# A change to a kernel

A Trainium2 kernel in raw Bass. Each change is traced through the code before it is run; then its result is given, and at the end why.

## The inputs

From the reference program:

~~~python
D_MODEL = 1024
BATCH = 1
SEQ = 256
DEPTH = 1
N_MIXERS = 2
EPS = 1e-6
ATT_Q_HEADS = 16
ATT_KV_HEADS = 4
ATT_GROUP = ATT_Q_HEADS // ATT_KV_HEADS
ATT_HEAD_DIM = 64
WINDOW = 128
ATT_BLOCK = 128
REL_BUCKETS = 32
REL_MAX_DIST = 128
RET_HEADS = 4
RET_QK_DIM = D_MODEL // RET_HEADS
RET_V_DIM = 2 * RET_QK_DIM
RET_CHUNK = 128
ROPE_BASE = 10000.0
FFN_HIDDEN = -(-8 * D_MODEL // (3 * 256)) * 256
DEPTH_2 = 2
GRID_W = 64
CTX_LEN = 256
LN_EPS = 1e-5
HEAD_DIM = 64
N_HEADS_A = D_MODEL // (2 * HEAD_DIM)
V_DIM = 2 * HEAD_DIM
QK_W = N_HEADS_A * 2 * HEAD_DIM
V_W = N_HEADS_A * V_DIM
ATTN_OUT = V_W
ATTN_SCALE = HEAD_DIM ** -0.5
Q_BLOCK = 128
ROPE_AXIS_PAIRS = HEAD_DIM // 4
CHUNK = 128
SGU_GROUPS = 4
SGU_W = D_MODEL // 2
SGU_GC = SGU_W // SGU_GROUPS
AB_IN = 2 * QK_W + V_W + 2 * SGU_W
AB_OUT = ATTN_OUT + SGU_W
AB_SPLITS = [QK_W, 2 * QK_W, 2 * QK_W + V_W, 2 * QK_W + V_W + SGU_W]
POOL_WINDOWS = (2, 4, 8, 16)
N_POOL_GROUPS = len(POOL_WINDOWS)
P_HEADS = 8
def setup_inputs(seed=0):
    out = dict(first_inputs(seed))
    for name, value in second_inputs(seed + 1).items():
        if name != "x":
            out[name + "_2"] = value
    return out
def setup_inputs(seed=0):
    import zlib
    import numpy as np
    out = dict(_drawn_inputs(seed))
    spreads = {}
    factors = {'att_sink': 64.0,
     'mix_norm_pre': 3.535,
     'mix_norm_post': 2.702,
     'ffn_norm_post': 3.246,
     'ada_b_2': 2.995,
     'diff_lam_2': 5.476,
     'diff_norm_g_2': 23.652,
     'sgu_ln_g_2': 22.225,
     'sgu_ln_b_2': 45.488,
     'sgu_b_2': 7.431,
     'pool_scale_2': 4.878}
    for name, (base, spread) in spreads.items():
        noise = np.random.default_rng([zlib.crc32(name.encode()), seed]).standard_normal(out[name].shape)
        drawn = base * np.exp(spread * noise) if base else spread * noise
        out[name] = __import__('jax').numpy.asarray(drawn.astype(out[name].dtype))
    for name, factor in factors.items():
        out[name] = (out[name] * factor).astype(out[name].dtype)
    return out
~~~

## The kernel

This version passes the check below. Parts that the changes do not touch are left out, as marked.

~~~python
from contextlib import ExitStack
import numpy as np
import concourse.bass as bass
from concourse import mybir
F32 = mybir.dt.float32
F32R = mybir.dt.float32r
U32 = mybir.dt.uint32
I32 = mybir.dt.int32
ALU = mybir.AluOpType
ACT = mybir.ActivationFunctionType
X = mybir.AxisListType.X
D = 1024
EPS = 1e-6
LN_EPS = 1e-5
ALPHA = 4.0 ** 0.25
HID = 2816
NEG = -1e30
QKV, WO, FI, FO, IN, AO, END = 0, 6, 10, 32, 43, 59, 65
QKV_ORDER = [0, 1, 4, 5, 2, 3]
WIN_ORDER = [0, 4, 8, 1, 5, 9, 2, 6, 10, 3, 7, 11, 14, 15, 12, 13]
AO_ORDER = [0, 1, 2, 4, 5, 3]
MOD_SLICE = [0, 1, 2, 3, 3, 4, 5, 6, 7, 8]
RING = list(range(2, 11)) + [13, 14, 15]
EARLY = {0: [7, 8, 9, 10], 1: [9, 10, 6, 13]}
class Once:
    def __init__(self, e):
        self.e, self.seen = e, {}
    def wait_ge(self, sem, value):
        if self.seen.get(id(sem), 0) < value:
            self.e.wait_ge(sem, value)
            self.seen[id(sem)] = value
def vada(m):
    return m + 1 + min(max(m - 23, 0), 8)
def quarters(n):
    return 8 if IN <= n < AO and 4 <= WIN_ORDER[n - IN] < 12 else 4
def make_plan():
    plan = []
    P = lambda *t: plan.append(t)
    turn = [0]
    def bank(rot):
        turn[0] += 1
        return rot[turn[0] % len(rot)]
    def ada(*ms):
        for m in ms:
            P("lda", m)
            P("ada", m)
    def gemm(n, *banks):
        for q in range(quarters(n)):
            P("gq", n, q, *banks)
    def split(n):
        P("split", n, 0)
        P("split", n, 1)
    def mod(s, b):
        P("modp", s, b)
        P("mod", s, b)
    def xt(i, c, b):
        P("xp", i, c, b)
        P("xt", i, c, b)
        if c:
            P("xl", i, c - 1)
        if c == 7:
            P("xl", i, c)
    def row(w, h, b):
        if h == 0:
            P("rowv", w)
        else:
            P("rowp", w, h - 1, b)
            P("rowa", w, h - 1, b)
    low, first = (0, 1, 2), (0, 1, 2, 4, 5, 6, 7, 3)
    P("init")
    P("rms", 0)
    P("normed", 0)
    for c in range(8):
        if c < 7:
            P("xp", 0, c, first[c])
    ada(*range(6))
    P("bias")
    P("be")
    ada(6)
    P("small2")
    ada(7)
    P("ldw", 0)
    P("split", 0, 0)
    P("split", 0, 1)
    mod(0, 3)
    P("xp", 0, 7, 3)
    P("ldw", 1)
    P("g", 1)
    for c in range(8):
        P("xt", 0, c, first[c])
        if c:
            P("xl", 0, c - 1)
    P("xl", 0, 7)
    split(1)
    for n in range(3):
        P("ldw", n + 2)
        ada(8 + 2 * n)
        gemm(n, n)
        P("evac", n)
        split(n + 2)
        ada(9 + 2 * n)
    P("ldw", 5)
    for q in range(2):
        P("gq", 3, q, 4)
    fill = {0: [(3, 2), (3, 3)], 1: [(4, 0), (4, 1)], 2: [(4, 2), (4, 3)], 3: [(5, 0), (5, 1)], 4: [(5, 2), (5, 3)]}
    fill |= {9 + 4 * i + q: [(WO + i, q)] for i in range(3) for q in range(4)}
    halves = {1: (5, 0), 2: (5, 1), 3: (6, 0), 4: (6, 1), 5: (7, 0), 6: (7, 1), 13: (8, 0), 14: (8, 1), 17: (9, 0),
              18: (9, 1), 20: (10, 0), 21: (10, 1)}
    adas = {0: 14, 1: 15} | {m - 9: m for m in range(16, 24)}
    for n in range(22):
        if 0 <= n - 5 < 16:
            P("ao", n - 5)
        if 0 <= n - 4 < 16:
            P("at", n - 4)
        if n == 5:
            P("modp", 1, 7)
        elif n == 17:
            P("modp", 2, 0)
        for k, q in fill.get(n, []):
            P("gq", k, q, *([k if k > 3 else 4] if k < WO else []))
            if k < WO and q == 3:
                P("evac", k)
        if 0 <= n - 2 < 16:
            P("an", n - 2)
        if n in adas:
            ada(adas[n])
        if n in halves:
            if halves[n][0] > 5 and halves[n][1] == 0:
                P("ldw", halves[n][0])
            P("split", *halves[n])
        if 0 <= n - 5 < 16:
            P("aol", n - 5)
        if n == 6:
            P("mod", 1, 7)
        elif n == 18:
            P("mod", 2, 0)
            P("gc")
        if n < 16:
            P("as", n)
        if n >= 19:
            row(0, n - 19, 1)
    P("ldw", FI + 1)
    gemm(WO + 3)
    P("post", 0, 0)
    P("post", 0, 1)
    P("pre")
    P("g", 2)
    for c in range(8):
        xt(1, c, bank(low))
    split(FI + 1)
    at = {2 * k: 24 + k for k in range(8)} | {18: 32, 20: 33}
    for i in range(22):
        n = FI + i
        P("ldw", n + 2)
        if i < 3:
            row(1, i, 3)
        if i in at:
            ada(at[i])
        if i == 16:
            mod(3, 3)
            mod(4, 3)
        gemm(n, bank(low))
        P("evac", n)
        split(n + 2)
    P("s12")
    at = {0: [34], 1: [35], 2: [36], 3: [37], 4: [38], 5: [39], 8: [40, 41], 9: [42]}
    for i in range(11):
        n = FO + i
        P("ldw", n + 2)
        ada(*at.get(i, []))
        if i == 7:
            mod(5, 3)
        gemm(n)
        if i < 10:
            split(n + 2)
    P("post", 1, 0)
    P("post", 1, 1)
    P("ring3")
    P("ldctx")
    P("ldlam")
    for c in range(8):
        xt(2, c, 4 + c % 4)
    split(IN + 1)
    def products():
        group, rope, pend = 0, 0, None
        for i in range(16):
            n, tile = IN + i, WIN_ORDER[i]
            for q in range(quarters(n)):
                b = 6 + group % 2
                P("gq", n, q, b)
                if q in (2, 5) and pend is not None:
                    P("rope2", *pend)
                    pend = None
                if q == 3:
                    P("evac", n, b, rope)
                    if tile < 8:
                        pend = (rope, tile)
                        rope += 1
                    group += 1
                elif q == 7:
                    P("evc", n, b)
                    group += 1
                if q == quarters(n) - 1:
                    P("ldw", n + 2)
                    split(n + 2)
                yield
    steps = iter(range(43, 72))
    mods = {47: 6, 55: 7, 63: 8}
    due = []
    def step(b):
        if len(due) > 1:
            mod(due[0], b)
            due.clear()
        elif due:
            due.append(None)
            return
        m = next(steps, None)
        if m is not None:
            ada(m)
            if m in mods:
                due.append(mods[m])
    def turn_head(h, b):
        P("xp", 4, h, b)
        P("xt", 4, h, b)
        P("xl", 4, h)
    def part(i):
        n = AO + i
        for q in range(4):
            P("gq", n, q)
            yield
            if q == 3 and i < 4:
                P("ldw", n + 2)
                split(n + 2)
    def fillers():
        yield from products()
        for i in range(5):
            yield from part(i)
    g = fillers()
    for k in range(20):
        if k < 8:
            xt(3, k, k % 4)
        if k == 8:
            P("lam")
            P("gn8")
        if k % 5 == 4:
            step(5)
        next(g)
    norms = {(14, 2): 0, (15, 0): 1, (15, 4): 2, (16, 0): 3}
    gates = {(16, 3): 0, (16, 4): 1, (17, 1): 2, (17, 3): 3}
    places = (1, 2, 3, 4, 5, 6, 7, 8, 9, 10, 11, 13)
    units = range(16)
    for n in range(18):
        for k in range(5):
            if k == 0:
                if n - 2 in units:
                    P("do", n - 2)
            elif k == 1:
                if n in units:
                    P("ds", n)
                if n - 2 in units:
                    P("dc", n - 2)
            elif k == 2:
                if n - 1 in units:
                    P("dt", n - 1)
                if n in units:
                    P("dm", n)
                if n > 4 and n % 4 == 1:
                    P("hs", n // 4 - 1)
            elif k == 3:
                if n - 1 in units:
                    P("da", n - 1)
                if n in units:
                    P("de", n)
                if n > 4 and n % 4 == 1:
                    P("hq", n // 4 - 1)
                if n > 5 and n % 4 in (2, 3):
                    turn_head(2 * ((n - 6) // 4) + n % 4 - 2, 4 if n < 14 else 3)
            else:
                if n in units:
                    P("dn", n)
                if n > 4 and n % 4 == 1:
                    P("hs2", n // 4 - 1)
            if (n, k) in norms:
                P("gn", norms[n, k])
            if k == 4 and n != 14 or k == 0 and n in places:
                step(5 if n < 15 else 2)
            if n in (6, 7, 8) and k == 4:
                row(2, n - 6, 5)
            if (n, k) in gates:
                P("gate", gates[n, k], k % 2)
            if (n, k) == (17, 0):
                P("rowv", 3)
            if n == 17 and k in (2, 4):
                row(3, k // 2, k // 2 - 1)
            next(g)
    turn_head(6, 2)
    next(g)
    turn_head(7, 3)
    P("rowv", 4)
    next(g)
    row(4, 1, 0)
    next(g)
    row(4, 2, 1)
    next(g)
    P("fold", 0)
    P("sc", 0)
    for _ in g:
        pass
    for _ in part(5):
        pass
    P("modp", 9, 0)
    high = (4, 5, 6)
    def column(ly, s4, i):
        b = high[(4 * s4 + i) % 3]
        pq, last = ("pq", ly, s4, i, 0, 256), ("pqe", ly, s4, i, 0, 256, b)
        return pq + (0, 4, b), pq + (4, 8, b), last
    def ramp(ly):
        def narrow(lo):
            for i in range(2):
                b = bank(high)
                P("pq", ly, 0, i, lo, lo + 128, 0, 8, b)
                P("pqe", ly, 0, i, lo, lo + 128, b)
        def wide(s4, i):
            plan.extend(column(ly, s4, i))
        narrow(0)
        P("rt", ly, 0, 0, 0)
        P("tt", ly, 1)
        narrow(128)
        P("rt", ly, 0, 0, 1)
        P("rt", ly, 0, 0, 2)
        wide(0, 2)
        for piece in (3, 4, 5):
            P("rt", ly, 0, 0, piece)
        wide(0, 3)
        P("ldq", ly, 6)
        P("ldq", ly, 7)
        P("h", ly, 0)
        P("rt", ly, 0, 1, 0)
        wide(1, 0)
        wide(1, 1)
    def rowsteps(w, b):
        yield [("rowv", w)]
        for q in range(2):
            yield [("rowp", w, q, b)]
            yield [("rowa", w, q, b)]
    def between(ly):
        for t in range(2):
            yield [("x", 2 * (2 * ly) + t)]
        if ly == 0:
            yield [("cols",)]
            for w in (5, 6, 7, 8):
                yield from rowsteps(w, 3)
        else:
            yield from rowsteps(9, 3)
        yield [("ldr", 2 * ly + 1)]
    def behind_peer(t):
        yield [("brn", t)]
        yield from ([], [])
        for half in range(2):
            yield [("btp", t, half)]
            yield [("bte", t, half)]
        yield []
        yield [("x", 2 + t)]
    def pool_in(t, s2, b):
        for q in range(2):
            yield [("pi", t, s2, q, b)]
            yield []
        yield [("pie", t, s2, b)]
    def rest(ly):
        if ly == 0:
            yield [("ldp", 0), ("ldp", 1)]
            yield from behind_peer(0)
            yield from pool_in(0, 0, 4)
        else:
            yield [("frn", 0)]
            yield [("x", 6), ("out", 0)]
    def beside(ly):
        at = [[] for _ in range(256)]
        for head in range(1, 16):
            t, h = divmod(head, 8)
            start, apart = (0, 1) if head == 1 else (16 * head - 20, 3)
            if head > 1:
                at[start - 6].append(("rt", ly, t, h, 0))
            for piece in range(1, 6):
                at[start + apart * (piece - 1)].append(("rt", ly, t, h, piece))
            if t == 0 and h > 2:
                for q in range(2):
                    one, two, copy = column(ly, h // 2, 2 * (h % 2) + q)
                    at[start - (13 if q else 20)].append(one)
                    at[start - (10 if q else 16)].append(two)
                    at[start - (7 if q else 12)].append(copy)
        at[9].append(("h", ly, 1))
        gaps = [j for j in range(49, 128) if j % 16 in (1, 4, 7, 9, 11, 13)]
        for j, what in zip(gaps, between(ly)):
# ... lines 395 to 398 left out
    def experts(ly):
        at = beside(ly)
        for m in range(256):
            n = 256 * ly + m
            P("ga", n)
            P("dot", n)
            P("tail", n)
            plan.extend(at[m])
    for ly in range(2):
        P("rn", ly, 0)
        if ly == 0:
            P("mod", 9, 0)
        P("tt", ly, 0)
        P("rn", ly, 1)
# ... lines 413 to 422 left out
        if ly == 0:
            P("ldp", 2)
            P("ldp", 3)
            def go(steps):
                for what in steps:
                    plan.extend(what)
            P("brn", 1)
            go(pool_in(0, 1, 5))
# ... lines 431 to 436 left out
            for c in range(8):
                P("band", c, bank(low))
            P("ldp", 5)
            for c in range(8):
                P("grp", c, bank(low))
            for i in range(6, 10):
                P("ldp", i)
# ... lines 444 to 450 left out
def tenants(plan):
# ... lines 452 to 455 left out
    for kind, *a in plan:
# ... lines 457 to 474 left out
        else:
            if kind == "ldp" and a[0] < 2:
                ring = "q"
            k = rings[ring][turn[ring] % len(rings[ring])]
            turn[ring] += 1
        own = (k, kind == "ga")
# ... lines 481 to 485 left out
    def __init__(self):
        self.n = 0
    def up(self):
        self.n += 1
        return self.n
NAME = {"xp": 3, "xt": 3, "mod": 2, "modp": 2, "gq": 3, "evac": 2, "rowp": 3, "rowa": 3, "pi": 4, "pie": 3, "band": 2, "grp": 2,
        "btp": 3, "bte": 3, "pqe": 5, "gate": 2}
class Places:
    def __init__(self, plan):
        self.at, count = {}, {}
        self.bank, self.ev, self.rs, self.rn = {}, {}, {}, {}
        self.tt_p, self.tt_a, self.tt_v = {}, {}, {}
        self.last_pq, self.pq_of, self.pqe_for, self.rope_part = {}, {}, {}, {}
# ... lines 499 to 501 left out
        for kind, *a in plan:
# ... lines 503 to 505 left out
            self.at[name] = count[group]
            if kind == "gq" and len(a) > 2:
                self.bank[a[0]] = a[2]
            if kind == "evac":
                n = a[0]
# ... lines 511 to 552 left out
            if kind == "pqe":
                ly, s4, i, lo, hi, b = a
                for t in range(lo // 128, hi // 128):
                    self.pqe_for[ly, t, 2 * s4 + i // 2] = count[kind]
        w = {t: IN + i for i, t in enumerate(WIN_ORDER)}
        self.ev_g, self.ev_u = self.ev[w[15]], [self.ev[w[12]], self.ev[w[13]]]
        self.keys, self.values = [self.evc[w[4 + p]] for p in range(4)], [self.evc[w[8 + p]] for p in range(4)]
    def __call__(self, *name):
        return self.at[name]
    @staticmethod
    def on_dve(kind, t, half):
        return half == 1 and t == (0 if kind == "tt" else 1)
def build(nc, I, out):
    ctx = ExitStack()
    with ctx:
        BASE = 16512
# ... lines 569 to 571 left out
        def at(name, kb, shape, dt=F32):
            return nc.alloc_sbuf_tensor_at(name, shape, dt, offset=BASE + int(kb * 1024))
        small_at = [52 * 1024]
        def sb(name, shape, dt=F32):
            n = 4 * int(np.prod(shape[1:]))
            o = small_at[0]
            small_at[0] += (n + 31) // 32 * 32
            assert small_at[0] <= 60 * 1024
            return nc.alloc_sbuf_tensor_at(name, shape, dt, offset=BASE + o)
        def sem(name):
            return ctx.enter_context(nc.semaphore(name))
        XS = at("XS", 0, [128, 2, D])
        H = at("H", 8, [128, 2, D])
        R = [at(f"R{i}", 16 + 4 * i, [128, D]) for i in range(6)]
        CP = at("CP", 40, [128, 912])
        ident, cosT, sinT = CP[:, 0:128], CP[:, 128:384], CP[:, 384:640]
        rotM, iota, flip = CP[:, 640:768], CP[:, 768:784], CP[:, 784:912]
        ACC = at("ACC", 44, [128, 2048])
        junk = at("junk", 60, [128, 1024])[:, :]
        XH, XL = at("XH", 64, [128, 8, 256], F32R), at("XL", 72, [128, 8, 256], F32R)
        WH = [at(f"WH{i}", 104 + 16 * i, [128, 2048], F32R) for i in range(2)]
        WL = [at(f"WL{i}", 112 + 16 * i, [128, 2048], F32R) for i in range(2)]
        XT = at("XT", 204, [128, 3, 256])
        QT, KT, VV = at("QT", 136, [128, 8, 256]), at("KT", 144, [128, 2, 256]), at("VV", 146, [128, 2, 256])
        BE = at("BE", 148, [128, 16, 384])
        Pb = [at(f"P{i}", kb, [128, 2, 256]) for i, kb in enumerate((172, 174, 176, 178, 202))]
        PTb = [at(f"PT{i}", 180 + 2 * i, [128, 4, 128]) for i in range(2)]
        ZB = at("ZB", 184, [128, 5, 16])
        AOH, AOL = at("AOH", 8, [128, 8, 256], F32R), at("AOL", 194, [128, 8, 256], F32R)
        tabk, relb, tabs = at("tabk", 186, [32, 1024]), at("relb", 190, [32, 16]), at("tabs", 191, [16, 512])
        GH, GL = at("GH", 136, [128, 22, 256], F32R), at("GL", 158, [128, 22, 256], F32R)
        SIL = [at(f"SIL{i}", 180 + 2 * i, [128, 512]) for i in range(3)]
        ACX = at("ACX", 190, [128, 2048])
        CH, CL = at("CH", 136, [128, 8, 256], F32R), at("CL", 144, [128, 8, 256], F32R)
        K2, V2, Q2 = at("K2", 152, [128, 8, 512]), at("V2", 168, [128, 4, D]), at("Q2", 184, [128, 8, 256])
        uT, gv = at("uT", 192, [128, 4, 256]), at("gv", 196, [128, 2, 512])
        RO = [at(f"RO{i}", 200 + 2 * i, [128, 512]) for i in range(2)]
        GSH, GSL = at("GSH", 136, [128, 4, 256], F32R), at("GSL", 140, [128, 4, 256], F32R)
        Eb = [at(f"E{i}", 24 + 2 * i, [128, 512]) for i in range(6)]
        aTb = [at(f"AT{i}", 36 + 2 * i, [128, 512]) for i in range(2)]
        OB = [at(f"OB{i}", 60 + 2 * i, [128, 4, 128]) for i in range(2)]
# ... lines 613 to 617 left out
        HT = at("HT", 64, [128, 8, 256])
        PQ, KK = at("PQ", 104, [128, 16, 256]), at("KK", 120, [128, 16, 128])
        SCR = at("SCR", 200, [128, 1280])
# ... lines 621 to 623 left out
        WS = [at(f"W{i}", 80 + 8 * i, [128, 2048]) for i in range(3)] + [
# ... lines 625 to 627 left out
        SM = at("SM", 200, [128, 3, 128])
# ... lines 629 to 631 left out
        CS = sb("CS", [128, 24])
        MC = [sb(f"MC{i}", [128, 48]) for i in range(3)]
        MX = sb("MX", [128, 16])
        G1c, G2c, G2c2 = sb("G1c", [128, 16]), sb("G2c", [128, 8]), sb("G2c2", [128, 16])
        GN, tiny = sb("GN", [128, 1]), sb("tiny", [128, 1])
        SZ = sb("SZ", [128, 16])
        bs, mv = sb("bs", [128, 2, 2, 6]), sb("mv", [128, 2, 2])
        st = sb("st", [128, 64])
        SK = sb("SK", [128, 16])
        TV, TI, TF = sb("TV", [128, 2, 16]), sb("TI", [128, 2, 16], U32), sb("TF", [128, 2, 16])
        BV, BI = sb("BV", [128, 16]), sb("BI", [128, 16], U32)
        BA, BAf, IA = sb("BA", [128, 32], U32), sb("BAf", [128, 32]), sb("IA", [128, 48])
        EI = [sb(f"EI{i}", [128, 128], I32) for i in range(2)]
        GT = [sb(f"GT{i}", [128, 128]) for i in range(2)]
        DOT, CF, CG = sb("DOT", [128, 128]), sb("CF", [128, 128]), sb("CG", [128, 128])
        mg = sb("mg", [128, 2])
        lam = st[:, 16:17]
        PS = ctx.enter_context(nc.psum_tensor("PS", [128, 8, 512], F32))
        tab_d = nc.dram_tensor("rel_tab", [16, 512], F32, kind="Internal")
# ... lines 651 to 656 left out
        def small_src(name):
            a = I[name]
            if name in ("ln_g_2", "ln_b_2"):
                a = a[0, 1:2, :]
            if len(a.shape) == 1:
                return a.rearrange("(a b) -> a b", b=128)
            return a.rearrange("r (a b) -> (r a) b", b=128)
        def spread(src):
            return src.partition_broadcast(128).rearrange("p a n -> p (a n)")
        def yb(t):
            return PS[:, 4 + 2 * t:6 + 2 * t, :].rearrange("p a b -> p (a b)")
        def fb(t):
            return PS[:, 2 * t:2 * t + 2, :].rearrange("p a b -> p (a b)")
        def two(b):
            return PS[:, b, :].rearrange("p (c n) -> p c n", c=2)
        def chunk(x, i, t):
            return x[:, i, t * 128:(t + 1) * 128]
        def heads(ap):
            return ap.rearrange("p (a b) -> p a b", a=8)
# ... lines 676 to 679 left out
        d_ctx, d_lam, d_gn, d_r5, d_r1, d_k, d_out = (sem("d_" + n) for n in (
            "ctx", "lam", "gn", "r5", "r1", "k", "out"))
        d_slot = [sem(f"d_slot{k}") for k in range(len(WS))]
        d_gath = {k: sem(f"d_gath{k}") for k in RING}
        g_init, g_an, g_gn8 = (sem("g_" + n) for n in ("init", "an", "gn8"))
        (p_small, p_mod, p_xt, p_bias, p_part, p_y, p_as, p_at, p_ao, p_row, p_rope, p_ds, p_dt, p_do, p_gate, p_tt,
         p_pq, p_rt, p_dg, p_pi, p_band, p_grp, p_po) = (sem("p_" + n) for n in (
             "small", "mod", "xt", "bias", "part", "y", "as", "at", "ao", "row", "rope", "ds", "dt", "do", "gate",
             "tt", "pq", "rt", "dg", "pi", "band", "grp", "po"))
        p_x = sem("p_x")
        (a_cs, a_sq, a_rt, a_nm, a_hi, a_xtm, a_xth, a_ev, a_ff, a_as, a_at, a_ao, a_rv, a_row, a_lam, a_gsq, a_ds,
         a_dt, a_ob, a_tt, a_pq, a_ex, a_ge, a_cg, a_dg, a_pi, a_band, a_grp) = (sem("a_" + n) for n in (
             "cs", "sq", "rt", "nm", "hi", "xtm", "xth", "ev", "ff", "as", "at", "ao", "rv", "row", "lam", "gsq",
             "ds", "dt", "ob", "tt", "pq", "ex", "ge", "cg", "dg", "pi", "band", "grp"))
        (v_own, v_small, v_ms, v_rs, v_nm, v_ada, v_mod, v_lo, v_g, v_xtm, v_xtl, v_sk, v_bias, v_as, v_am, v_ad, v_an,
         v_ao, v_gc, v_nb, v_adh, v_add, v_ff, v_ffl, v_s12, v_rp, v_rope, v_lam, v_gn, v_gm, v_gvn, v_gb, v_gx, v_dm, v_dn,
         v_hs, v_fold, v_sc, v_rb, v_rn, v_tt, v_r7, v_sub, v_ei, v_gt, v_h, v_x, v_cols, v_dot) = (
             sem("v_" + n) for n in (
                 "own", "small", "ms", "rs", "nm", "ada", "mod", "lo", "g", "xtm", "xtl", "sk", "bias", "as", "am",
                 "ad", "an", "ao", "gc", "nb", "adh", "add", "ff", "ffl", "s12", "rp", "rope", "lam", "gn", "gm", "gvn",
                 "gb", "gx", "dm", "dn", "hs", "fold", "sc", "rb", "rn", "tt", "r7", "sub", "ei", "gt", "h",
                 "x", "cols", "dot"))
        def slot(*name):
            k, n, _ = where[name]
            return WS[k], d_gath[k] if name[0] == "ga" else d_slot[k], 16 * (n + 1)
# ... lines 705 to 719 left out
        def last_in(k):
            return [name for name, place in where.items() if place[0] == k][-1]
        y_free = [vacated(last_in(11)), vacated(last_in(12))]
        ROWS = [(MC[0][:, 16:24], R[0], R[1][:, :], 0.0), (MC[0][:, 40:48], R[1], junk, 0.0),
# ... lines 724 to 727 left out
        XTS = [(H, XH, XL, G1c, MC[0]), (H, XH, XL, G2c, MC[0][:, 24:32]), (XS, XH, XL, G1c, MC[1]),
# ... lines 729 to 742 left out
        def in_kind(n):
            t = WIN_ORDER[n - IN]
            return "q" if t < 4 else "k" if t < 8 else "v" if t < 12 else "u" if t < 14 else "g"
        def slab(w, r0, c0):
            return w[r0:r0 + 512, c0:c0 + 512].rearrange("(k p) n -> p k n", p=128)
        def by_k(ap, k):
            return ap[:, :].rearrange("p (k n) -> p k n", k=k)
        def arena(ly):
            return (p_part, 65) if ly == 0 else (p_po, 1)
        def tt_done(name):
            return nth.tt_a[name], nth.tt_v[name]
# ... lines 754 to 839 left out
        def _(e):
            w = Once(e)
            for kind, *a in plan:
# ... lines 843 to 874 left out
                elif kind == "ga":
# ... lines 876 to 881 left out
                    w.wait_ge(*arena(ly))
                    w.wait_ge(p_mod, 10)
                    e.indirect_dma_start(out=WS[k][:, :], out_offset=None, in_=I[f"k_uv{ly}"][:, :],
                                         in_offset=bass.IndirectOffsetOnAxis(ap=EI[t][:, j:j + 1], axis=0)).then_inc(
                        d_gath[k], 16)
        @block.scalar
        def _(e):
            w = Once(e)
            def act(o, i, f, **kw):
                return e.activation(o, i, f, **kw)
            def sqrt_of(z, n, scale=1.0):
                w.wait_ge(v_ms, n)
                act(z, z, ACT.Sqrt, scale=scale).then_inc(a_rt, 1)
            for kind, *a in plan:
# ... lines 896 to 970 left out
                elif kind == "evac":
                    n = a[0]
                    b = a[1] if len(a) > 1 else nth.bank[n]
                    if n < IN:
                        w.wait_ge(p_part, n + 1)
# ... lines 976 to 1049 left out
                elif kind == "rowv":
# ... lines 1051 to 1054 left out
                    else:
                        w.wait_ge(v_mod, 7 if r < 6 else 10)
                    if r == 1:
                        w.wait_ge(a_sq, 8)
# ... lines 1059 to 1153 left out
                elif kind == "pqe":
                    ly, s4, i, lo, hi, b = a
                    w.wait_ge(p_pq, nth.pq_of[ly, s4, i, lo])
                    w.wait_ge(*arena(ly))
                    act(PQ[:, 4 * s4 + i, lo:hi], PS[:, b, lo:hi], ACT.Copy).then_inc(a_pq, 1)
                elif kind == "rt" and a[3] == 3:
                    ly, t, h, _ = a
# ... lines 1161 to 1189 left out
        def _(e):
            w = Once(e)
            own = Count()
            def rstd(z, n, eps, place):
                e.tensor_scalar(z, z, 1.0 / n, eps, ALU.mult, ALU.add).then_inc(v_ms, 1)
                w.wait_ge(a_rt, place)
                e.reciprocal(z, z).then_inc(v_rs, 1)
                w.wait_ge(v_rs, place)
# ... lines 1198 to 1218 left out
            def affine(dst, src, grow, brow):
                e.tensor_tensor(dst, src, grow[:, :], ALU.mult).then_inc(v_own, 1)
                w.wait_ge(v_own, own.up())
                return e.tensor_tensor(dst, dst, brow[:, :], ALU.add)
            def low(dl, z, dh, u):
                w.wait_ge(a_xth, u + 1)
                e.tensor_tensor(dl, z, dh.bitcast(F32), ALU.subtract).then_inc(v_xtl, 1)
            for kind, *a in plan:
# ... lines 1227 to 1294 left out
                elif kind == "ada":
# ... lines 1296 to 1300 left out
                    for x in range(2 if both else 1):
                        dst, col = (ACX, 16) if x else (ACC, 0 if m < 24 else 8)
                        sc = CS[:, col + m % 8:col + m % 8 + 1]
                        if m % 8 == 0:
                            if m:
                                w.wait_ge(p_mod, m // 8 + (1 if m > 24 else 0))
                            if m == 24:
                                w.wait_ge(p_part, FI)
                            e.tensor_scalar(dst[:, :], d[:, :], sc, None, ALU.mult).then_inc(v_ada, 1)
                        else:
                            w.wait_ge(v_ada, vada(m - 1) - (1 - x if both else 0))
                            e.scalar_tensor_tensor(out=dst[:, :], in0=d[:, :], scalar=sc, in1=dst[:, :], op0=ALU.mult,
                                                   op1=ALU.add).then_inc(v_ada, 1)
                elif kind == "mod":
                    s, b = a
                    i = MOD_SLICE[s]
                    w.wait_ge(p_mod, s + 1)
                    w.wait_ge(v_small, 1 if i < 3 else 3)
                    dst = MX[:, :] if s == 4 else MC[i // 3][:, i % 3 * 16:i % 3 * 16 + 16]
                    o = c_ab + 16 * i if i < 3 else c_ab2 + 16 * (i - 3)
                    bias = (C1 if i < 3 else C2)[:, o:o + 16]
                    e.tensor_tensor(dst, PS[:, b, 0:16], bias, ALU.add).then_inc(v_mod, 1)
                elif kind == "split":
                    n, i = a
# ... lines 1325 to 1328 left out
                elif kind == "g":
                    if a[0] == 1:
                        w.wait_ge(v_mod, 1)
                        e.scalar_tensor_tensor(out=G1c[:, 0:8], in0=MC[0][:, 8:16], scalar=1.0, in1=C1[:, c_mp:c_mp + 8],
                                               op0=ALU.add, op1=ALU.mult).then_inc(v_g, 1)
                    else:
                        w.wait_ge(v_mod, 3)
                        e.scalar_tensor_tensor(out=G2c[:, :], in0=MC[0][:, 32:40], scalar=1.0, in1=C1[:, c_fp:c_fp + 8],
                                               op0=ALU.add, op1=ALU.mult).then_inc(v_g, 1)
                elif kind == "s12":
                    w.wait_ge(v_mod, 5)
                    e.tensor_scalar(G1c[:, 0:8], MC[1][:, 8:16], 1.0, None, ALU.add).then_inc(v_s12, 1)
                    e.tensor_scalar(G1c[:, 8:16], MX[:, 8:16], 1.0, None, ALU.add).then_inc(v_s12, 1)
# ... lines 1342 to 1357 left out
                elif kind == "xl":
                    i, c = a
                    u = nth.use["xt", i, c] - 1
                    low(XTS[i][2][:, c, :], XT[:, u % 3, :], XTS[i][1][:, c, :], u)
                elif kind == "evac":
                    n = a[0]
                    if FI <= n < FO and (n - FI) % 2:
                        g = (n - FI) // 2
                        b = nth.bank[n]
                        z = SIL[g % 3]
                        w.wait_ge(p_part, n + 1)
# ... lines 1369 to 1406 left out
                elif kind == "gc":
                    w.wait_ge(v_mod, 2)
                    e.tensor_tensor(MC[0][:, 16:24], MC[0][:, 16:24], C1[:, 88:96], ALU.mult).then_inc(v_gc, 1)
                    w.wait_ge(v_mod, 3)
                    e.tensor_tensor(MC[0][:, 40:48], MC[0][:, 40:48], C1[:, 96:104], ALU.mult).then_inc(v_gc, 1)
                elif kind == "lam":
# ... lines 1413 to 1456 left out
                elif kind == "gate":
# ... lines 1458 to 1468 left out
                    e.tensor_tensor(x, x, uT[:, g, :], ALU.mult).then_inc(v_gx, 1)
                    low(GSL[:, g, :], x, GSH[:, g, :], u)
                elif kind == "dm":
                    n = a[0]
# ... lines 1473 to 1526 left out
                elif kind == "sc":
                    ly = a[0]
                    M = MC[1 + ly]
                    gcol, bcol = C3[:, 16 * ly:16 * ly + 8], C3[:, 16 * ly + 8:16 * ly + 16]
                    w.wait_ge(a_row, 10 if ly == 0 else 18)
                    w.wait_ge(v_mod, 7 if ly == 0 else 10)
                    if ly:
                        w.wait_ge(a_tt, nth.tt_a["tt", 0, 1])
# ... lines 1535 to 1600 left out
                elif kind == "cols":
                    M = MC[2]
                    w.wait_ge(v_mod, 8)
                    e.tensor_scalar(M[:, 8:16], M[:, 8:16], 1.0, None, ALU.add).then_inc(v_own, 1)
                    w.wait_ge(v_own, own.up())
# ... lines 1606 to 1694 left out
        def _(e):
            w = Once(e)
            free = {b: [] for b in range(8)}
            def take(b):
                for s, n in free[b]:
                    w.wait_ge(s, n)
            def mm3(o, lh, ll, rh, rl, first, last):
                e.matmul(o, lh, rh, start=first, stop=False)
                e.matmul(o, lh, rl, start=False, stop=False)
                return e.matmul(o, ll, rh, start=False, stop=last)
            def turned(i, k):
                w.wait_ge(a_xth, nth.use["xt", i, k])
                w.wait_ge(v_xtl, nth.use["xt", i, k])
            def split_half(n, i):
                w.wait_ge(a_hi, 2 * n + i + 1)
                w.wait_ge(v_lo, 2 * n + i + 1)
            def to_t(n, i, b, q):
                h, l = WH[n % 2], WL[n % 2]
                xh, xl = XTS[i][1:3]
                m = q // 2
                for k in range(4 * (q % 2), 4 * (q % 2) + 4):
                    turned(i, k)
                    split_half(n, k // 4)
                    z = slice(k * 256 + m * 128, k * 256 + m * 128 + 128)
                    p = mm3(PS[:, b, m * 256:(m + 1) * 256], h[:, z], l[:, z], xh[:, k, :], xl[:, k, :], k == 0, k == 7)
                return p
            def to_n(n, i, b, q):
                h, l = WH[n % 2], WL[n % 2]
                xh, xl = XTS[i][1:3]
                t = q // 2
                for k in range(4 * (q % 2), 4 * (q % 2) + 4):
                    turned(i, k)
                    split_half(n, k // 4)
                    z = slice(k * 256, k * 256 + 256)
                    p = mm3(PS[:, b, t * 256:(t + 1) * 256], chunk(xh, k, t), chunk(xl, k, t), h[:, z], l[:, z], k == 0,
                            k == 7)
                return p
            def out_part(n, i, r, nk, x, q):
                h, l = WH[n % 2], WL[n % 2]
                k, t = q // 2, q % 2
                if 2 * i + 2 == nk:
                    k, t = t, k
                xh, xl = x(2 * r + k, t)
                first, last = 2 * i + k == 0, 2 * i + k == nk - 1
                split_half(n, k)
                for j in range(2):
                    b = 4 + 2 * t + j
                    z = slice(k * 1024 + j * 512, k * 1024 + j * 512 + 512)
                    if first:
                        take(b)
                    p = mm3(PS[:, b, :], xh, xl, h[:, z], l[:, z], first, last)
                if 2 * i + 2 == nk and q == 1:
                    p.then_inc(p_y, 1)
                return p
            def both(xh, xl):
                return lambda i, t: (chunk(xh, i, t), chunk(xl, i, t))
            def xin(i, t):
                if i < 8:
                    turned(4, i)
                    return chunk(XTS[4][1], i, t), chunk(XTS[4][2], i, t)
                w.wait_ge(a_xth, nth.use["gate", i - 8])
                w.wait_ge(v_xtl, nth.use["gate", i - 8])
                return chunk(GSH, i - 8, t), chunk(GSL, i - 8, t)
            for kind, *a in plan:
                if kind == "init":
                    w.wait_ge(d_sm, 128)
                    w.wait_ge(d_cp, 16)
                    e.transpose(PS[:, 0, 0:128], SM[:, 0, :], ident).then_inc(p_small, 1)
                    free[0] = [(v_small, 1)]
                elif kind == "small2":
                    w.wait_ge(d_sm2, 144)
                    for z in (1, 2):
                        take(3)
                        e.transpose(PS[:, 3, 0:128], SM[:, z, :], ident).then_inc(p_small, 1)
                        free[3] = [(v_small, z + 1)]
                elif kind == "bias":
                    w.wait_ge(d_tab, 32)
                    take(3)
                    e.matmul(PS[0:16, 3, :], relb[:, :], tabk[:, 0:512], start=True, stop=True).then_inc(p_bias, 1)
                    free[3] = [(v_bias, 1)]
                elif kind == "modp":
                    s, b = a
                    src = ACX if s == 4 else ACC
                    w.wait_ge(g_init, 2)
                    w.wait_ge(v_ada, vada(8 * MOD_SLICE[s] + 7))
                    take(b)
                    for j in range(16):
                        p = e.matmul(PS[:, b, j:j + 1], src[:, j * 128:(j + 1) * 128], ones[:, 0:1],
                                     start=True, stop=True)
                    p.then_inc(p_mod, 1)
                    free[b] = [(v_mod, s + 1)]
                elif kind == "xp":
                    i, c, b = a
                    src = XTS[i][0]
                    if i < 2:
                        n = i and (3 if c > 3 else 2)
                        w.wait_ge(a_nm, n or 1)
                        w.wait_ge(v_nm, n or 1)
                    elif i == 2 and c < 4:
                        w.wait_ge(v_adh, 4)
                    elif i == 2:
                        w.wait_ge(v_add, 4)
                    elif i == 3:
                        w.wait_ge(d_ctx, 16)
                    else:
                        w.wait_ge(v_hs, c // 2 + 1)
                    take(b)
                    for t in range(2):
                        x = OB[c // 2 % 2][:, 2 * (c % 2) + t, :] if i == 4 else src[:, t, c * 128:(c + 1) * 128]
                        p = e.transpose(PS[:, b, t * 128:(t + 1) * 128], x, ident)
                    p.then_inc(p_xt, 1)
                    free[b] = [(a_xtm if c % 2 else v_xtm, nth.turned_by["xt", i, c])]
                elif kind == "gq":
                    n, q = a[:2]
                    if n < WO:
                        b = a[2]
                        if q == 0:
                            take(b)
                        p = to_t(n, 0, b, q) if QKV_ORDER[n] < 5 else to_n(n, 0, b, q)
                        free[b] = [(a_ev, nth.ev[n])]
                    elif n < FI:
                        c = 4 * (n - WO) + 4
                        w.wait_ge(a_ao, c)
                        w.wait_ge(v_ao, c)
                        p = out_part(n, n - WO, n - WO, 8, both(AOH, AOL), q)
                    elif n < FO:
                        b = a[2]
                        if q == 0:
                            take(b)
                        p = to_t(n, 1, b, q)
                        half = (n - FI) % 2
                        free[b] = [(v_ff, (n - FI) // 2 + 1)] if half else [(a_ev, nth.ev[n])]
                    elif n < IN:
                        w.wait_ge(a_ff, 11)
                        w.wait_ge(v_ffl, 11)
                        p = out_part(n, n - FO, n - FO, 22, both(GH, GL), q)
                    elif n < AO:
                        b = a[2]
                        if q % 4 == 0:
                            take(b)
                        work = to_t if in_kind(n) in "qku" else to_n
                        p = work(n, 3 if q > 3 else 2, b, q % 4)
# ... lines 1837 to 1846 left out
                elif kind == "as":
# ... lines 1848 to 1850 left out
                    for j in range(2):
                        hp = slice(64 * j, 64 * j + 64)
                        take(j)
                        p = e.matmul(PS[:, j, 0:256], QT[hp, 4 * s2 + i, t * 128:(t + 1) * 128],
                                     KT[hp, s2, :], start=True, stop=True)
                    p.then_inc(p_as, 1)
                    free[0], free[1] = [(v_as, 2 * n + 1)], [(v_as, 2 * n + 2)]
                elif kind == "at":
                    n = a[0]
                    P, b = Pb[n % 5], 2
                    w.wait_ge(g_an, n + 1)
                    take(b)
                    for q in range(4):
                        j, kb = q // 2, q % 2
# ... lines 1865 to 1867 left out
                elif kind == "ao":
                    n = a[0]
                    s2, i, t = units[n]
                    PT = PTb[n % 2]
                    w.wait_ge(a_at, n + 1)
                    w.wait_ge(a_ev, nth.ev[3])
                    take(3)
                    for j in range(2):
                        g = 2 * s2 + j
# ... lines 1877 to 1881 left out
                elif kind == "rowp":
                    r, q, b = a
                    via = ROWS[r][2]
                    w.wait_ge(a_rv, r + 1)
                    take(b)
                    for c in range(4):
                        p = e.matmul(PS[:, b, c * 128:(c + 1) * 128], via[:, (4 * q + c) * 128:(4 * q + c + 1) * 128],
# ... lines 1889 to 1891 left out
                elif kind == "rope2":
                    i, b = a[0], 4
                    w.wait_ge(a_ev, nth.ev[nth.rope_part[i]])
                    take(b)
                    e.matmul(PS[:, b, :], rotM, RO[i % 2][:, :], start=True, stop=True).then_inc(p_rope, 1)
                    free[b] = [(v_rp, i + 1)]
                elif kind == "ds":
# ... lines 1899 to 1902 left out
                    for m in range(2):
                        hp, b = slice(64 * m, 64 * m + 64), m
                        take(b)
                        p = e.matmul(PS[:, b, :], Q2[hp, hd, t * 128:(t + 1) * 128], K2[hp, hd, :], start=True, stop=True)
                        free[b] = [(a_ds, 2 * n + m + 1)]
                    p.then_inc(p_ds, 1)
                elif kind == "dt":
                    n = a[0]
                    E = Eb[2 * (n % 3)]
                    w.wait_ge(v_dn, n + 1)
                    take(2)
                    for kb in range(4):
                        p = e.transpose(PS[:, 2, kb * 128:(kb + 1) * 128], E[:, kb * 128:(kb + 1) * 128], ident)
                    p.then_inc(p_dt, 1)
                    free[2] = [(a_dt, n + 1)]
                elif kind == "do":
# ... lines 1919 to 1921 left out
                    w.wait_ge(a_ev, nth.values[hd // 2])
                    take(3)
                    for kb in range(4):
                        p = e.matmul(PS[:, 3, 0:128], aTb[n % 2][:, kb * 128:(kb + 1) * 128],
# ... lines 1926 to 1928 left out
                elif kind == "gate":
                    g, b = a
                    w.wait_ge(v_gvn, 2)
                    w.wait_ge(d_gn, 64)
                    take(b)
                    for t in range(2):
                        p = e.matmul(PS[:, b, t * 128:(t + 1) * 128], gv[:, t, g * 128:(g + 1) * 128], wsT[:, g, :],
# ... lines 1936 to 1944 left out
                elif kind in ("tt", "btp"):
                    t = a[1] if kind == "tt" else a[0]
                    w.wait_ge(v_rn, nth.rn["rn", *a] if kind == "tt" else nth.rn["brn", t])
                    for half in range(2) if kind == "tt" else (a[1],):
                        b = 2 * t + half
                        take(b)
                        for c in range(4 * half, 4 * half + 4):
                            p = e.transpose(PS[:, b, (c % 4) * 128:(c % 4) * 128 + 128], XS[:, t, c * 128:(c + 1) * 128],
# ... lines 1953 to 1960 left out
                elif kind == "pq":
                    ly, s4, i, lo, hi, k0, k1, b = a
                    for t in range(2) if hi == 256 else (0,):
                        na, nv = tt_done(("tt", ly, t))
                        w.wait_ge(a_tt, na)
                        if nv:
                            w.wait_ge(v_tt, nv)
                    if k0 == 0:
                        take(b)
                    for k in range(k0, k1):
                        d, arrived, count = slot("ldq", ly, 2 * s4 + k // 4)
                        w.wait_ge(arrived, count)
                        p = e.matmul(PS[:, b, lo:hi], by_k(d, 4)[:, k % 4, i * 128:(i + 1) * 128], HT[:, k, lo:hi],
                                     start=(k == 0), stop=(k == 7))
                    p.then_inc(p_pq, 1)
                    if k1 == 8:
                        free[b] = [(a_pq, nth("pqe", ly, s4, i, lo))]
                elif kind == "rt" and a[3] == 0:
                    ly, t, h, _ = a
                    w.wait_ge(a_pq, nth.pqe_for[ly, t, h])
                    w.wait_ge(d_k, 16 * (ly + 1))
                    take(7)
                    for q in range(2):
                        c = 2 * h + q
# ... lines 1985 to 1987 left out
                elif kind == "tail":
# ... lines 1989 to 1992 left out
                    for q in range(2):
                        if j == 0:
                            take(2 * t + q)
                        p = e.matmul(PS[:, 2 * t + q, :], dgb[n % 4][:, :], d[:, D + q * 512:D + (q + 1) * 512],
                                     start=(j == 0), stop=(j == 127))
                    p.then_inc(p_dg, 1)
                elif kind == "pi":
# ... lines 2000 to 2006 left out
                    if q == 0:
                        take(b)
                    for k in range(4):
                        i = 4 * q + k
# ... lines 2011 to 2014 left out
                elif kind == "band":
# ... lines 2016 to 2019 left out
                    w.wait_ge(arrived, count)
                    take(b)
                    for t in range(2):
                        p = e.matmul(PS[:, b, 0:256], Z[:, t, c * 128:(c + 1) * 128], bd[:, c // 2, t, :], start=(t == 0),
# ... lines 2024 to 2026 left out
                elif kind == "grp":
# ... lines 2028 to 2032 left out
                    w.wait_ge(arrived, count)
                    take(b)
                    for k in range(2):
                        p = e.matmul(PS[:, b, 0:256], wg[:, g, k, (c % 2) * 128:(c % 2) * 128 + 128], mT[:, 2 * g + k, :],
# ... lines 2037 to 2039 left out
                elif kind == "po":
                    w.wait_ge(a_grp, 8)
                    for t in range(2):
                        for j in range(2):
                            b = 4 + 2 * t + j
                            take(b)
                            for i in range(8):
                                d, arrived, count = slot("ldp", 6 + i // 2)
# ... lines 2048 to 2051 left out
def constants():
# ... lines 2053 to 2079 left out
    for g, w in enumerate((2, 4, 8, 16)):
        for p in range(256):
            lo, hi = max(p - w // 2, 0), min(p + w - w // 2, 256)
            band[g, lo:hi, p] = 1.0 / (hi - lo)
            band[g, p, p] -= 1.0
    band = band.reshape(4, 2, 128, 256).transpose(2, 0, 1, 3).reshape(128, 2048).astype(f)
    return {"k_cp": cp, "k_tab": tab, "k_band": band}
def tiled(w):
    n = w.shape[1] // 256
    return np.ascontiguousarray(w.reshape(8, 128, n, 256).transpose(2, 1, 0, 3).reshape(n, 128, 2048))
_INS = ["x", "c", "rel_bias", "att_sink", "ada_w", "ada_b", "mix_norm_pre", "mix_norm_post",
# ... lines 2091 to 2093 left out
def kernel(**inputs):
# ... lines 2095 to 2116 left out
    aps = {n: nc.dram_tensor("in_" + n, a.shape, _mybir.dt.from_np(a.dtype), kind="ExternalInput").ap()
           for n, a in arrays.items()}
    out = nc.dram_tensor("out_0", (1, 256, 1024), _mybir.dt.float32, kind="ExternalOutput").ap()
# ... lines 2120 to 2123 left out
~~~

## The check

Each version is built for the chip and then run in the instruction-level simulator with its race detector on. The run must end, and the outputs must be finite and agree with the reference within bounds. A version can fail by a data race, a semaphore race, a deadlock, NaN or inf, wrong values, a read of memory that it has not written, or a refusal by the build. The simulator fills memory that was never written with NaN and refuses most reads of bytes that still belong to an earlier tile.

## Change 1, to the kernel above

~~~diff
--- before.py
+++ after.py
@@ -53,6 +53,11 @@
     def mod(s, b):
         P("modp", s, b)
         P("mod", s, b)
+    def gemm_mod(n, s, *banks):
+        for q in range(4):
+            P("gq", n, q, *banks)
+            P("modp", s, 3, q)
+        P("mod", s, 3)
     def xt(i, c, b):
         P("xp", i, c, b)
         P("xt", i, c, b)
@@ -156,10 +161,10 @@
             row(1, i, 3)
         if i in at:
             ada(at[i])
-        if i == 16:
-            mod(3, 3)
-            mod(4, 3)
-        gemm(n, bank(low))
+        if i in (16, 17):
+            gemm_mod(n, i - 13, bank(low))
+        else:
+            gemm(n, bank(low))
         P("evac", n)
         split(n + 2)
     P("s12")
@@ -169,8 +174,9 @@
         P("ldw", n + 2)
         ada(*at.get(i, []))
         if i == 7:
-            mod(5, 3)
-        gemm(n)
+            gemm_mod(n, 5)
+        else:
+            gemm(n)
         if i < 10:
             split(n + 2)
     P("post", 1, 0)
@@ -206,19 +212,23 @@
                 yield
     steps = iter(range(43, 72))
     mods = {47: 6, 55: 7, 63: 8}
-    due = []
+    due, ripe = [], []
     def step(b):
-        if len(due) > 1:
-            mod(due[0], b)
-            due.clear()
-        elif due:
-            due.append(None)
+        if due:
+            ripe.append(b)
             return
         m = next(steps, None)
         if m is not None:
             ada(m)
             if m in mods:
-                due.append(mods[m])
+                due.extend((mods[m], part) for part in range(4))
+    def sums():
+        if due and ripe:
+            s, part = due.pop(0)
+            P("modp", s, ripe[0], part)
+            if part == 3:
+                P("mod", s, ripe[0])
+                ripe.clear()
     def turn_head(h, b):
         P("xp", 4, h, b)
         P("xt", 4, h, b)
@@ -244,10 +254,11 @@
             P("gn8")
         if k % 5 == 4:
             step(5)
+        sums()
         next(g)
     norms = {(14, 2): 0, (15, 0): 1, (15, 4): 2, (16, 0): 3}
     gates = {(16, 3): 0, (16, 4): 1, (17, 1): 2, (17, 3): 3}
-    places = (1, 2, 3, 4, 5, 6, 7, 8, 9, 10, 11, 13)
+    places = range(14)
     units = range(16)
     for n in range(18):
         for k in range(5):
@@ -292,6 +303,7 @@
                 P("rowv", 3)
             if n == 17 and k in (2, 4):
                 row(3, k // 2, k // 2 - 1)
+            sums()
             next(g)
     turn_head(6, 2)
     next(g)
@@ -1773,16 +1785,19 @@
                     e.matmul(PS[0:16, 3, :], relb[:, :], tabk[:, 0:512], start=True, stop=True).then_inc(p_bias, 1)
                     free[3] = [(v_bias, 1)]
                 elif kind == "modp":
-                    s, b = a
+                    s, b = a[:2]
+                    lo, hi = (4 * a[2], 4 * a[2] + 4) if len(a) > 2 else (0, 16)
                     src = ACX if s == 4 else ACC
                     w.wait_ge(g_init, 2)
                     w.wait_ge(v_ada, vada(8 * MOD_SLICE[s] + 7))
-                    take(b)
-                    for j in range(16):
+                    if lo == 0:
+                        take(b)
+                    for j in range(lo, hi):
                         p = e.matmul(PS[:, b, j:j + 1], src[:, j * 128:(j + 1) * 128], ones[:, 0:1],
                                      start=True, stop=True)
-                    p.then_inc(p_mod, 1)
-                    free[b] = [(v_mod, s + 1)]
+                    if hi == 16:
+                        p.then_inc(p_mod, 1)
+                        free[b] = [(v_mod, s + 1)]
                 elif kind == "xp":
                     i, c, b = a
                     src = XTS[i][0]
~~~

### Trace

1. The hunks in order:
   - `gemm_mod(n, s, *banks)` is new: four `gq` quarters, each followed by a quarter of `modp` in bank 3, then `mod`.
   - The FI loop's `mod(3, 3)` and `mod(4, 3)` at i=16 become `gemm_mod` at i=16 (s=3) and i=17 (s=4).
   - The FO loop's `mod(5, 3)` at i=7 becomes `gemm_mod(n, 5)`.
   - `step` now queues quarters in `due` and banks in `ripe`; `sums` emits one quarter per trip.
   - `sums()` is called before `next(g)` in the prologue and in the main loop; `places` becomes `range(14)`.
   - The tensor engine's `modp` takes an optional part: columns 4p to 4p+3, `take(b)` only for part 0, `p_mod` and `free[b]` only for part 3.

2. Quarter arithmetic. For parts 0 to 3, `lo, hi` are (0,4), (4,8), (8,12), (12,16). All 16 columns that `mod` reads, `PS[:, b, 0:16]`, are written, each by one matmul with `start=True, stop=True`. `p_mod` still rises once per s, so `w.wait_ge(p_mod, s + 1)` keeps its meaning. The increment sits on column 15 alone; the Trainium skill's TensorE page says matmuls start and complete in program order, so it covers the earlier quarters too. Calls without a part, s=0, 1, 2, 9, give (0,16) as before.

3. Does a quarter's `start=True` disturb the `gq` accumulation left open between quarters? The skill's PSUM page limits the cleared bits to the bank of the output. In FI the `gq` bank comes from `low` = 0, 1, 2 and the sums use 3. In FO `out_part` uses `b = 4 + 2 * t + j`, 4 to 7, against 3. In the IN loop `gq` uses `6 + group % 2` and the sums use 5. No bank is shared.

4. FI sums. `at` gives ada 24..31 at i=0,2,..,14, and 32 at i=18. s=3 waits `vada(31)` = 31+1+8 = 40, met by the ada at i=14. s=4 reads ACX and runs at i=17, before ada 32 in the plan. Ada 32 waits `p_mod` at 32//8+1 = 5, the increment of s=4. Bank 3 for s=4: `take(3)` waits `v_mod` 4, and `mod` 3 stands at the end of i=16's `gemm_mod`, before it. Row 1 uses bank 3 only at i<3. On the Vector queue `mod` 4 precedes `evac` FI+17; the tensor engine reaches the last quarter right after the last `gq`, needing nothing from that evac. No cycle.

5. Is ACX overwritten before its later read? ACX spans 190 to 198 KB. SIL ends at 186, GL at 180. AOL belongs to the finished first part, and Q2, uT and gv start only with IN products, which follow i=17 on the tensor queue and are gated by `p_part`. The later read stays inside its lifetime.

6. FO sum. s=5 waits `vada(39)`; ada 39 is at i=5. Ada 40 at i=8 waits `p_mod` 6, which s=5 supplies at i=7. `quarters(n)` is 4 there, matching `range(4)`; `gemm_mod(n, 5)` passes no bank, like the `gemm(n)` it replaces. `s12` waits `v_mod` 5 and stands after both FI sums.

7. Step schedule by hand. Prologue calls at k=4, 9, 14, 19 issue 43 to 46; `due` is empty, so `sums` does nothing. Main loop:
   - (0,0): ada 47, due = four parts of s=6; `ripe` empty, so nothing yet.
   - (0,4): ripe=[5], part 0.
   - (1,0): ripe=[5,5], part 1. (1,1): part 2. (1,2): part 3, `mod` 6, ripe cleared.
   - (1,4): ada 48, waiting `p_mod` 6+1 = 7, supplied by s=6 at (1,2).
   - n=2 to 4: ada 49 to 54. (5,0): ada 55, due s=7. Parts at (5,4), (6,0), (6,1), (6,2). (6,4): ada 56, waiting `p_mod` 8, supplied.
   - n=7 to 9: 57 to 62. (10,0): 63. Parts at (10,4), (11,0), (11,1), (11,2). (11,4): 64, waiting `p_mod` 9, supplied.
   - n=12, 13: 65 to 68. (15,4), (16,4), (17,4): 69, 70, 71.
   The calls number 4+14+17 = 35 and the needs 29 adas plus 6 calls spent on `ripe` = 35. All 29 adas are issued, so `("modp", 9, 0)`, waiting `vada(71)`, is satisfiable.

8. Can another user enter bank 5 between quarters, where no `take` stands? The windows are (0,4)-(1,2), (5,4)-(6,2), (10,4)-(11,2). `row(2, n - 6, 5)` runs at (6,4), which is only `rowv`, then at (7,4) and (8,4); all outside the windows. `ds` takes 0 and 1, `dt` 2, `do` 3, rope 4, `turn_head` 4 for n<14. The AO `part` uses bank 5: products yield 8·8+8·4 = 96 times, 20 in the prologue, so AO begins at trip 76, (15,1). The last sum ended at (11,2). The first quarter at (10,4) takes the release that the row left. This closes.

9. Do mods arrive before their consumers? `rowv` 2 at (6,4) waits `v_mod` 7; `mod` 6 is at (1,2). `cols` waits 8 and `sc` 7, both later. DVE's `mod` at (1,2) waits `p_mod` 7, and before that the tensor engine needs only earlier things such as `v_dn` 1 for `dt` 0, written at (0,4). No cycle.

10. ACC stability across quarters. The next writer is the m%8==0 ada, which waits for `p_mod`; between parts no ada is issued, because `step` returns while `due` is non-empty. In FI and FO no `ada` lies inside `gemm_mod`. ACC cannot change halfway.

11. Slot turns. Moving ada calls changes which WS slot each `lda` or `ldw` gets. `slot` reads the place from the computed plan; the bodies of `tenants` and `vacated` are left out, so this rests on their general form. `Places` counts four `modp` entries under one name, but no printed line looks a `modp` place up; waits use literal `p_mod` values.

12. Weighing. No step found a fault. The riskiest new access is the unguarded middle quarter in bank 5; the window table of step 8, with `row` at (7,4) and AO at (15,1), closes it. The remaining doubt lies in left-out slot bookkeeping. The version is expected to pass.

Verdict before the run: it passes the check (chance of passing: 90 in 100).

### Result

The version passed the check. It also gave the right result on a Trainium2 chip.

## Why change 1 passed

A near version deadlocked:

~~~text
DeadlockException: Deadlock detected!
simulate(): machine quiescent with 6 timeline(s) still parked — deadlock:
  Core 0: PE is stuck at I-16477 (EventSemaphore, just before kernel.py:1796): v_ada (Sem203) is 79 and must be >= 80. Everything found on this core that adds to it has run; DVE I-8806 (TensorScalarPtr, kernel.py:1324) is the last in program order.
  Core 0: PL is stuck at I-608 (EventSemaphore, just before kernel.py:896): v_ei (Sem241) is 0 and must be >= 1. DVE I-8918 (TensorCopy, kernel.py:1688) would add 1, but comes 41 instructions after I-8850, where DVE is stuck; 31 more instructions would add to it.
[cut]
~~~

From that version to this one:

~~~diff
--- before.py
+++ after.py
@@ -259,5 +259,5 @@
     norms = {(14, 2): 0, (15, 0): 1, (15, 4): 2, (16, 0): 3}
     gates = {(16, 3): 0, (16, 4): 1, (17, 1): 2, (17, 3): 3}
-    places = (1, 2, 3, 4, 5, 6, 7, 8, 9, 10, 11, 13)
+    places = range(14)
     units = range(16)
     for n in range(18):
~~~

The easiest thing to break is the call budget of `step`. While `due` is non-empty, a call to `step` only appends to `ripe` and returns, so each `mod` now costs up to two calls. The last sum, `P("modp", 9, 0)`, needs every `ada` up to 71: `MOD_SLICE[9]` is 8, so the wait is `vada(71)` = 71 + 1 + 8 = 80.

With `places = range(14)` there are 4 + 14 + 17 = 35 calls. They cover 29 `ada` (43 to 71) plus 6 spent on `ripe`.

The near version kept twelve `places`, so 33 calls. There 47 falls at (0,4) and s=6 costs one call; s=7 and s=8 cost two each. That leaves 28 `ada`, the last being 70, and `v_ada` ends at 79. The message says exactly this: PE waits for `v_ada` "is 79 and must be >= 80", and everything that adds to it has run. Pool's wait on `v_ei` is downstream.

In the kernel before the change, the same twelve places sufficed: the second call after a due sum emitted `mod` and went on to an `ada`, so a sum cost one call, 29 + 3 = 32 of 33.

The deciding rule comes from the code: a wait is met only if the plan emits at least as many increments as the wait asks for. The message confirms it.

The trace in hindsight. The forecast was right. Step 7 decided it: it ran the schedule and matched 35 calls to 35 needs, ending at `ada` 71 in (17,4), which is the very budget that the near version missed by one. Step 11 rested on the left-out bodies of `tenants` and `vacated`; the pass settles in the simulator that the moved slot turns are sound there, and the chip's right result agrees for that run. The bank 5 window of step 8, named as the riskiest access, holds on recount: row work at (7,4) and (8,4), last quarter at (11,2), output product from (15,1).

To carry over. When a change makes a plan generator spend more of its calls on waiting, count the calls against the items still to be issued, and compare the last semaphore value emitted with the largest one waited for.
